# A change to a kernel

A Trainium2 kernel in raw Bass. Each change is traced through the code before it is run; then its result is given, and at the end why.

## The inputs

From the reference program:

~~~python
D_MODEL = 1024
BATCH = 1
SEQ = 256
DEPTH = 1
HEAD_DIM = 64
N_HEADS_MOBA = 8
N_HEADS_SB = 8
D_MOBA = N_HEADS_MOBA * HEAD_DIM
D_SB = N_HEADS_SB * HEAD_DIM
MOBA_BLOCK = 256
MOBA_TOP_K = 3
Q_CHUNK = 128
ROPE_THETA = 500000.0
ROPE_DIM = HEAD_DIM // 4
D_FF = 2816
FFN_RES = 0.5
EPS = 1e-6
D_IN = 3 * D_MOBA + 3 * D_SB + 2 * D_MODEL
NEG = -1e30
DEPTH_2 = 2
CHUNK = 64
N_MEM = 256
A_GROUPS = 4
A_GROUP_DIM = 128
A_WIDTH = A_GROUPS * A_GROUP_DIM
A_BLOCK = 128
FOX_HEADS = 8
FOX_HEAD_DIM = 64
FOX_WIDTH = FOX_HEADS * FOX_HEAD_DIM
Q_BLOCK = 128
POOL_WINDOWS = (2, 4, 8, 16)
POOL_GROUP_DIM = 128
POOL_WIDTH = len(POOL_WINDOWS) * POOL_GROUP_DIM
CONV_WIDTH = 512
CONV_K = 3
MIX_WIDTH = 1024
EVEN_IN = 2 * A_WIDTH + 3 * FOX_WIDTH + FOX_HEADS
ODD_IN = POOL_WIDTH + 3 * CONV_WIDTH
XA_HEADS = 4
XA_HEAD_DIM = 128
XA_WIDTH = XA_HEADS * XA_HEAD_DIM
D_FF_2 = -(-(8 * D_MODEL) // (3 * 256)) * 256
N_EVEN = (DEPTH_2 + 1) // 2
N_ODD = DEPTH_2 // 2
def setup_inputs(seed=0):
    out = dict(first_inputs(seed))
    for name, value in second_inputs(seed + 1).items():
        if name != "x":
            out[name + "_2"] = value
    return out
def setup_inputs(seed=0):
    import zlib
    import numpy as np
    out = dict(_drawn_inputs(seed))
    spreads = {}
    factors = {'b_gate': 8.0,
     'g_xa_2': 8.0,
     'g_mem_2': 5.558,
     'xa_gq_2': 8.0,
     'xa_gk_2': 8.0,
     'e_g_qn_2': 5.912,
     'e_g_kn_2': 5.207,
     'o_s_pool_2': 2.95}
    for name, (base, spread) in spreads.items():
        noise = np.random.default_rng([zlib.crc32(name.encode()), seed]).standard_normal(out[name].shape)
        drawn = base * np.exp(spread * noise) if base else spread * noise
        out[name] = __import__('jax').numpy.asarray(drawn.astype(out[name].dtype))
    for name, factor in factors.items():
        out[name] = (out[name] * factor).astype(out[name].dtype)
    return out
~~~

## The kernel

This version passes the check below. Parts that the changes do not touch are left out, as marked.

~~~python
from contextlib import ExitStack
import numpy as np
import concourse.bass as bass
from concourse import mybir
from concourse.alu_op_type import AluOpType as ALU
F32 = mybir.dt.float32
F32R = mybir.dt.float32r
I32 = mybir.dt.int32
U16 = mybir.dt.uint16
ACT = mybir.ActivationFunctionType
AX = mybir.AxisListType
P = 128
T = 256
NT = T // P
# ... lines 15 to 98 left out
def two_block_kernel(nc, d, out):
    ctx = ExitStack()
    with ctx:
# ... lines 102 to 147 left out
        rsum = sb("rsum", [P, 2, 2])
        rinv = sb("rinv", [P, 2, 2])
# ... lines 150 to 196 left out
        bank = [ctx.enter_context(nc.psum_tensor(f"bank{i}", [P, 512], F32)) for i in range(8)]
# ... lines 198 to 258 left out
        ws_ready = sem("ws_ready")
        gv_in = sem("gv_in")
        ident_in = sem("ident_in")
        wf_high = sem("wf_high")
        wf_low = sem("wf_low")
        pool_chain = sem("pool_chain")
        act_chain = sem("act_chain")
        dve_chain = sem("dve_chain")
        mix_evac_a = sem("mix_evac_a")
        mix_evac_d = sem("mix_evac_d")
        gate_evac = sem("gate_evac")
        sig_done = sem("sig_done")
        mg_ready = sem("mg_ready")
        mgt_psum = sem("mgt_psum")
        mgt_high = sem("mgt_high")
        mgt_low = sem("mgt_low")
        even_evac_a = sem("even_evac_a")
        even_evac_d = sem("even_evac_d")
        sq_done = sem("sq_done")
        hssq_done = sem("hssq_done")
        hr_ready = sem("hr_ready")
        heads_normed = sem("heads_normed")
        f_psum = sem("f_psum")
        f_copied = sem("f_copied")
        f_sum = sem("f_sum")
        f_pre = sem("f_pre")
        f_log = sem("f_log")
        f_ready = sem("f_ready")
        cum_psum = sem("cum_psum")
        aug_ready = sem("aug_ready")
        vn_ready = sem("vn_ready")
        sgu_psum = sem("sgu_psum")
        ya_ready = sem("ya_ready")
        ya_psum = sem("ya_psum")
        ya_high = sem("ya_high")
        ya_low = sem("ya_low")
        fin_in = sem("fin_in")
        mem_in = sem("mem_in")
        memk_evac_a = sem("memk_evac_a")
        memk_evac_d = sem("memk_evac_d")
        memv_evac_a = sem("memv_evac_a")
        memv_evac_d = sem("memv_evac_d")
        band_in = sem("band_in")
        odd_evac_a = sem("odd_evac_a")
        odd_evac_d = sem("odd_evac_d")
        pool_psum = sem("pool_psum")
        pool_evac = [sem("pool_evac_a"), sem("pool_evac_d")]
        yc_psum = sem("yc_psum")
        yc_high = sem("yc_high")
        yc_low = sem("yc_low")
        xg_ready = sem("xg_ready")
        xgt_psum = sem("xgt_psum")
        xgt_evac = [sem("xgt_evac_a"), sem("xgt_evac_d")]
        gbt_psum = sem("gbt_psum")
        yd_ready = sem("yd_ready")
        yd_high = sem("yd_high")
        yd_low = sem("yd_low")
        stored = sem("stored")
        class HeadSems:
            def __init__(self, tag, stick=False, cross=False):
                self.qt_psum = sem(tag + "_qt_psum")
                self.qt_evac_a = sem(tag + "_qt_evac_a")
                if not cross:
                    self.qt_evac_d = sem(tag + "_qt_evac_d")
                self.s_psum = sem(tag + "_s_psum")
                self.s_read = sem(tag + "_s_read")
                self.sm_exp = sem(tag + "_sm_exp")
                self.sm_probs = sem(tag + "_sm_probs")
                self.pt_psum = sem(tag + "_pt_psum")
                self.pt_evac = sem(tag + "_pt_evac")
                self.pv_psum = sem(tag + "_pv_psum")
                self.y_high = sem(tag + "_y_high")
                self.y_low = sem(tag + "_y_low")
                if stick:
                    self.soft_done = sem(tag + "_soft_done")
                    self.arg_done = sem(tag + "_arg_done")
                    self.sb_probs = sem(tag + "_sb_probs")
        mix_at, fox_at = HeadSems("mix", stick=True), HeadSems("fox")
        xa_at = HeadSems("xa", cross=True)
        MIX_HEADS = [("sb", h) for h in range(8)] + [("moba", h) for h in range(8)]
        FOX_HEADS = [("fox", h) for h in range(8)]
        MERGED_BANKS = [6, 7, 0, 1]
        XA_T_BANKS = [6, 3]
        XA_Y_BANKS = [7, 2]
        A_LAG = 3
        QT_BANKS = [6, 6, 4, 4]
        MIX_SCORES = [13, 17, 21, 25, 29, 32, 35, 38]
        MIX_T = [17, 18, 21, 22, 25, 26, 29, 30, 32, 33, 35, 36, 38, 39, 40, 41]
        MIX_PV = [21, 25, 29, 32, 35, 38, 40, 42]
        def head_cols(h):
            return slice(64 * h, 64 * h + 64)
        xv = d["x"][0].rearrange("(t p) c -> p t c", p=P)
        def xt_piece(a, b):
            return d["h_xT"][a * P * T:b * P * T].rearrange("(p k t) -> p k t", p=P, t=T)
        block = ctx.enter_context(nc.Block())
        @block.sync
        def _(sp):
            Z_FREE = {}
            for f, n in ((1, FIRST["branch_moba"] + 1), (2, FIRST["xq0"]), (3, FIRST["xq1"])):
                u = FIRST[f"ffn{f}"]
                Z_FREE[min(v for v in range(u, u + 6) if SLOT[v] >= NRAW)] = n
            def free_raw(u, c=0):
                if not isinstance(c, int):
                    sp.wait_ge(low_done, u - NFFN + 1 + 6 * c)
                    return
                u += 6 * c
                if BEFORE[u] is not None:
                    sp.wait_ge(low_done, BEFORE[u] + 1)
                if u in Z_FREE:
                    sp.wait_ge(units_used, Z_FREE[u])
            def load_square(u, w, k0, n0):
                free_raw(u)
                for j in range(2):
                    sp.dma_start(raws[SLOT[u]][:, 512 * j:512 * j + 512],
                                 w[:, k0 + j, n0:n0 + 512]).then_inc(loaded[SLOT[u]], 16)
            def load_chunk(u, w, n0, kts=KT):
                for i in range(kts // 2):
                    load_square(u + i, w, 2 * i, n0)
            def load_quarters(u, w):
                for i, (kq, h) in enumerate(QUARTERS):
                    free_raw(u + i)
                    for j in range(2):
                        dst = raws[SLOT[u + i]][:, 512 * j:512 * j + 512].rearrange("p (k n) -> p k n", k=2)
                        k0 = 4 * kq + 2 * j
                        sp.dma_start(dst, w[:, k0:k0 + 2, 256 * h:256 * h + 256]).then_inc(loaded[SLOT[u + i]], 16)
            def load_gate_up(u, f, i, chunk, c=0):
                free_raw(u, c)
                dst = raws[SLOT[u]].rearrange("p (k g n) -> p g k n", k=2, g=2)
                for g in range(2):
                    sp.dma_start(dst[:, g], ffn_w[f][g][:, 2 * i:2 * i + 2, bass.ds(FC * chunk, FC)])\
                      .then_inc(loaded[SLOT[u]], 16)
            def load_down(u, f, k, c=0):
                free_raw(u, c)
                for j in range(2):
                    sp.dma_start(raws[SLOT[u]][:, 512 * j:512 * j + 512],
                                 ffn_w[f][2][:, bass.ds(k, 1), 512 * j:512 * j + 512])\
                      .then_inc(loaded[SLOT[u]], 16)
            def load_ffn(f):
                u = FIRST[f"ffn{f}"]
                def load_pass(c):
                    for i in range(4):
                        load_gate_up(u + 4 + i, f, i, c + 1, c)
                    for k in range(2):
                        load_down(u + 8 + k, f, 2 * c + k, c)
                if f == 0:
                    load_front()
                else:
                    for i in range(4):
                        load_gate_up(u + i, f, i, 0)
                    load_pass(0)
                with sp.Fori(1, NFC - 1, 1) as c:
                    load_pass(c)
                for k in range(2):
                    load_down(u + 64 + k, f, 2 * (NFC - 1) + k)
            def load_xt(n, a, b):
                sp.dma_start(xT[:, a:b, :], xt_piece(a, b)).then_inc(xt_in[n], 16)
            def load_front():
                for u in range(EARLY):
                    load_early_unit(u)
                for u in range(3, 5):
                    load_xt(u, 2 * u - 2, 2 * u)
                    for k in range(2):
                        first_half(u, k, slice(0, 512), loaded[SLOT[u]])
                for k in range(2):
                    first_half(5, k, slice(0, 512), loaded[SLOT[5]])
                sp.dma_start(ident[:], d["c_ident"]).then_inc(ident_in, 16)
# ... lines 425 to 482 left out
        def _(pool):
            links = [0]
            def link(ins):
                links[0] += 1
                ins.then_inc(pool_chain, 1)
                pool.wait_ge(pool_chain, links[0])
# ... lines 489 to 493 left out
            def token_rstd(stat, n):
                pool.wait_ge(ssq_done, 2 * (n + 1))
                c = slice(2 * stat, 2 * stat + 2)
                link(pool.tensor_scalar(msq[:, c], ssq[:, c], 1.0 / D, EPS, ALU.mult, ALU.add))
                pool.tensor_tensor(rstd[:, c], msq[:, c], half_neg[:, 0:2], ALU.pow).then_inc(rstd_ready, 1)
            def head_rstd(n, slot, count, width, scaled=False):
                pool.wait_ge(hssq_done, n + 1)
                a, b = (1.0, width * EPS) if scaled else (1.0 / width, EPS)
                link(pool.tensor_scalar(hmsq[:, slot, 0:count], hssq[:, slot, 0:count], a, b, ALU.mult, ALU.add))
# ... lines 503 to 513 left out
            link(pool.tensor_copy(pos_f[:], pos_i[:]))
            for t in range(NT):
                ins = pool.tensor_scalar(ang[:, t, :], invf[:], pos_f[:, t:t + 1], None, ALU.mult)
            link(ins)
            MAGIC = 1.5 * 2.0 ** 23
            for _ in range(2):
                link(pool.tensor_scalar(turn[:], ang[:], float(1.0 / (2.0 * np.pi)), MAGIC, ALU.mult, ALU.add))
                link(pool.tensor_scalar(turn[:], turn[:], MAGIC, None, ALU.subtract))
                link(pool.tensor_copy(turn_h[:], turn[:]))
                link(pool.tensor_tensor(turn_l[:], turn[:], turn_h[:].bitcast(F32), ALU.subtract))
                for part in two_pi_parts():
                    for n_part in (turn_h[:].bitcast(F32), turn_l[:]):
                        link(pool.tensor_scalar(turn_p[:], n_part, part, None, ALU.mult))
                        link(pool.tensor_tensor(ang[:], ang[:], turn_p[:], ALU.subtract))
# ... lines 528 to 584 left out
        def _(act):
            links = [0]
            def link(ins):
                links[0] += 1
                ins.then_inc(act_chain, 1)
                act.wait_ge(act_chain, links[0])
# ... lines 591 to 765 left out
            def scores_step(at, heads, i):
                kind, _ = heads[i]
                act.wait_ge(at.s_read, i + 1)
                if kind == "sb":
                    s = soft[:, i % 2, :]
                    link(act.activation(s, scores[:, i % 2, :], ACT.Abs))
                    link(act.activation(s, s, ACT.Exp, scale=-1.0))
# ... lines 773 to 776 left out
                for t, (a, b) in enumerate(((0, P), (P, 3 * P))):
                    ins = act.activation(probs[:, i % 4, a:b], scores[:, i % 2, a:b], ACT.Exp,
                                         bias=rneg[:, i % 2, t:t + 1], accum_out=rsum[:, i % 2, t:t + 1])
                ins.then_inc(at.sm_exp, 1)
# ... lines 781 to 899 left out
            km_turn(0)
            split(u0 + 7)
            load_tables(EXP_LN_SET)
            evac(u0 + 8, 0, 3, z[:, :, 1, :], even_evac_a)
            act.wait_ge(f_pre, 1)
            link(act.activation(logt[:], logf[:], ACT.Abs))
            link(act.activation(logt[:], logt[:], ACT.Exp, scale=-1.0))
            act.activation(logt[:], logt[:], ACT.Ln, bias=1.0).then_inc(f_log, 1)
            load_tables(GELU_SET)
            split(u0 + 8)
            head_squares(z[:, :, 1, :], ((even_evac_a, 2), (even_evac_d, 2)))
            splits(u0 + 9, 2)
            km_join(0)
            split(u0 + 11)
            evac(u0 + 12, 2, 3, z[:, :, 3, :], even_evac_a, ACT.Gelu_apprx_tanh, (0, 1))
            head_squares(z[:, :, 3, :], ((even_evac_a, 3),))
            def aug_evac(m, g, gain):
                act.wait_ge(fox_at.qt_psum, 4 * m + g + 1)
                copy(augT[0:66, m, 2 * g:2 * g + 2, :], bank[6][0:66, :], vecs[0:66, gain:gain + 1])\
                    .then_inc(fox_at.qt_evac_a, 1)
            q_gain, k_gain = COL["e_g_qn_2"], COL["e_g_kn_2"]
            split(u0 + 12)
            aug_evac(0, 0, q_gain)
            split(u0 + 13)
            aug_evac(0, 2, q_gain)
            split(u0 + 14)
            aug_evac(1, 0, k_gain)
            split(u0 + 15)
            aug_evac(1, 2, k_gain)
            evac(u0 + 16, 4, 3, z[:, :, 2, :], even_evac_a, ACT.Gelu_apprx_tanh, (0, 1))
            load_tables(EXP_SET)
            def memory_high_1(i):
                act.wait_ge(units_used, u0 + 17 + i)
                for k in (2 * i, 2 * i + 1):
                    col = COL["g_mem_2"] + KT + k
                    copy(aTh[:, k, :], memT[:, k, :], vecs[:, col:col + 1]).then_inc(a_high, 1)
            for i in range(4):
                split(u0 + 16 + i)
                if i > 0:
                    memory_high_1(i - 1)
            evac(u0 + 20, 0, 3, z[:, :, 4, :], even_evac_a)
            memory_high_1(3)
            for g in range(2):
                act.wait_ge(ya_psum, g + 1)
                copy(yTh[:, 2 * g:2 * g + 2, :], bank[6 + g][:, :]).then_inc(ya_high, 1)
            for i in range(12):
                split(FIRST["mem_k1"] + i)
                if i == 4:
                    evac(FIRST["mem_k1"] + 4, 2, MEM_STAT, kz[1], memk_evac_a)
                if i == 8:
                    evac(FIRST["mem_v1"] + 4, 0, MEM_STAT, vm[1], memv_evac_a)
                    head_squares(kz[1], ((memk_evac_a, 2), (memk_evac_d, 2)))
                head_steps(fox_at, FOX_HEADS, i, 4)
            splits(FIRST["e_out"] + 4, 4)
            def cross(l):
                at, norm, u = xa_at, 4 + 3 * l, FIRST[f"xq{l}"]
                xt_high(norm, 0)
                xt_high(norm, 1)
                split(u)
                token_ssq(norm, x)
                load_tables(EXP_SET)
                rstd_known(norm)
                for h in range(2):
                    act.wait_ge(units_used, u + 3 + h)
                    c = slice(256 * h, 256 * h + 256)
                    copy(z[:, 0, 0, c], bank[4 - 4 * h][:, 0:256], rs(norm, 0)).then_inc(even_evac_a, 1)
                    head_squares(z[:, :, 0, c], ((even_evac_a, 6 + 2 * l + h), (even_evac_d, 4 + 2 * l + h)), junk[:, 0:512])
                    act.wait_ge(at.qt_psum, 2 * l + h + 1)
                    copy(qTx[:, 2 * h:2 * h + 2, :], bank[6 + h][:, :], vecs[:, COL["xa_gq_2"] + l:COL["xa_gq_2"] + l + 1])\
                        .then_inc(at.qt_evac_a, 1)
                for i in range(7):
                    if 2 <= i < 6:
                        pt_step(at, 4 * l + i - 2, 512, bank[XA_T_BANKS[i % 2]])
                    if i >= 5:
                        split(u + i - 4)
                    if i < 4:
                        act.wait_ge(at.s_read, 4 * l + i + 1)
                        for t in range(NT):
                            ins = act.activation(probs[:, i, T * t:T * t + T], bank[2 + i][:, T * t:T * t + T],
# ... lines 979 to 985 stand in the diff
                splits(u + 3, 3)
            cross(0)
            ffn(2)
            u0, uo = FIRST["o_in"], FIRST["o_out"]
            xt_high(6, 0)
            xt_high(6, 1)
            split(u0)
            token_ssq(6, x)
            splits(u0 + 1, 3)
            rstd_known(6)
            evac(u0 + 4, 0, 6, z[:, :, 0, :], odd_evac_a)
            splits(u0 + 4, 2)
            act.wait_ge(pool_psum, 1)
            copy(poolT[:, 0:2, :], bank[4][:, :]).then_inc(pool_evac[0], 1)
            splits(u0 + 6, 2)
            for g in range(4):
                act.wait_ge(yc_psum, g // 2 + 1)
                copy(yTh[:, g, :], bank[6 + g // 2][:, T * (g % 2):T * (g % 2) + T],
                     vecs[:, COL["o_s_pool_2"] + g:COL["o_s_pool_2"] + g + 1]).then_inc(yc_high, 1)
            evac(u0 + 8, 2, 6, z[:, :, 1, :], odd_evac_a)
            splits(u0 + 8, 2)
            km_join(1)
            splits(u0 + 10, 2)
            evac(u0 + 12, 0, 6, z[:, :, 2, :], odd_evac_a)
            splits(u0 + 12, 3)
            act.wait_ge(xgt_psum, 1)
            copy(xgT[:, 0:2, 2:258], bank[4][:, :]).then_inc(xgt_evac[0], 1)
            split(u0 + 15)
            evac(u0 + 16, 2, 6, z[:, :, 3, :], odd_evac_a)
            splits(uo, 2)
            for g in range(2):
                act.wait_ge(yd_ready, g + 1)
                copy(yTh[:, 4 + 2 * g:6 + 2 * g, :], convT[:, 2 * g:2 * g + 2, :]).then_inc(yd_high, 1)
            splits(uo + 2, 6)
            cross(1)
            ffn(3)
        @block.vector
        def _(dve):
            links = [0]
            def link(ins):
                links[0] += 1
                ins.then_inc(dve_chain, 1)
                dve.wait_ge(dve_chain, links[0])
            def rs(stat, t):
                return rstd[:, 2 * stat + t:2 * stat + t + 1]
            def split(u, c=0):
                u = u + LEAD
                if isinstance(c, int):
                    u, c = u + 6 * c, 0
                    if u >= TOTAL:
                        return
                dve.wait_ge(high_done, u + 1 + 6 * c)
                dve.tensor_tensor(wl[:, u % NSPLIT, :], raws[SLOT[u]],
                                  wh[:, u % NSPLIT, :].bitcast(F32), ALU.subtract).then_inc(low_done, 1)
            def splits(u, n):
                for i in range(n):
                    split(u + i)
            def xt_low_pair(norm, g):
                fill, col = NORM_FILL[norm]
                dve.wait_ge(a_high, 8 * fill + 2 * g + 2)
                for j in range(2):
                    k = 2 * g + j
                    dve.scalar_tensor_tensor(aTl[:, k, :], bank[6 + g % 2][:, T * j:T * j + T],
                                             vecs[:, col + k:col + k + 1], aTh[:, k, :].bitcast(F32),
                                             ALU.mult, ALU.subtract).then_inc(a_low, 1)
            def xt_low(norm, half):
                for g in (2 * half, 2 * half + 1):
                    xt_low_pair(norm, g)
            def hand_over(alpha, banks, ready, done, norm, last_units):
                left = list(last_units)
                def update(half, t, a, b):
                    c = slice(512 * half + a, 512 * half + b)
                    return dve.scalar_tensor_tensor(x[:, t, c], bank[banks[half] + t][:, a:b], alpha, x[:, t, c],
                                                    ALU.mult, ALU.add)
                for half in range(2):
                    if half == 0 and ready[0] == ready[1]:
                        sem_, n = ready[0]
                        dve.wait_ge(sem_, n)
                        for a in (0, T):
# ... lines 1065 to 1159 left out
            def before_hand_over():
                dve.wait_ge(vecs_in, 16)
                col = COL["e_g_qn_2"]
                link(dve.tensor_scalar(vecs[0:64, col:col + 1], vecs[0:64, col:col + 1], 0.125, None, ALU.mult))
                q, k = COL["xa_gq_2"], COL["xa_gk_2"]
                link(dve.tensor_tensor(vecs[:, q:q + 2], vecs[:, q:q + 2], vecs[:, k:k + 2], ALU.mult))
# ... lines 1166 to 1177 left out
            def rotate(m):
# ... lines 1179 to 1191 left out
                link(last)
# ... lines 1193 to 1199 left out
            def scores_step(at, heads, i):
# ... lines 1201 to 1203 left out
                if i >= 2:
# ... lines 1205 to 1207 left out
                    else:
                        n_sb = sum(k == "sb" for k, _ in heads)
                        dve.wait_ge(at.sm_exp, i - 1 - n_sb)
# ... lines 1211 to 1215 left out
                link(ins)
                dve.tensor_reduce(rneg[:, i % 2, 0:1], s[:, 0:P], AX.X, ALU.max, negate=True)
                dve.tensor_reduce(rneg[:, i % 2, 1:2], s[:, P:384], AX.X, ALU.max, negate=True).then_inc(at.s_read, 1)
            def weights_step(at, heads, i):
                kind, _ = heads[i]
                n_sb = sum(k == "sb" for k, _ in heads)
                if kind == "sb":
                    s, q = scores[:, i % 2, :], sp_sum
                    dve.wait_ge(at.soft_done, i + 1)
                    link(dve.scalar_tensor_tensor(q[:, :], s, 0.0, soft[:, i % 2, :], ALU.max, ALU.add))
# ... lines 1226 to 1228 left out
                    link(ins)
                    dve.tensor_tensor(s, s, csum[:, :], ALU.subtract).then_inc(at.arg_done, 1)
                    return
                dve.wait_ge(at.sm_exp, i + 1 - n_sb)
                link(dve.reciprocal(rinv[:, i % 2, :], rsum[:, i % 2, :]))
                for t, (a, b) in enumerate(((0, P), (P, 384))):
                    ins = dve.tensor_scalar(probs[:, i % 4, a:b], probs[:, i % 4, a:b], rinv[:, i % 2, t:t + 1], None, ALU.mult)
                ins.then_inc(at.sm_probs, 1)
# ... lines 1237 to 1302 left out
            def merge(n):
                a, b = slice(512 * n, 512 * n + 512), slice(D + 512 * n, D + 512 * n + 512)
                dve.wait_ge(units_used, FIRST["branch_moba"] + 2 + 2 * n)
                for t in range(NT):
                    link(dve.tensor_tensor(gates[:, t, a], gates[:, t, a], bank[4 - 4 * n + t][:, :], ALU.mult))
# ... lines 1308 to 1400 left out
            split(u0 + 12)
            aug_evac(0, 1, q_gain)
            split(u0 + 13)
            aug_evac(0, 3, q_gain)
            v3 = z[:, :, 3, :]
            link(head_scale(3, 2, 4, v3, by_heads(v3, 4)))
            split(u0 + 14)
            aug_evac(1, 1, k_gain)
            dve.wait_ge(gv_in, 16)
            for t in range(NT):
                ins = dve.tensor_tensor(v3[:, t, :], v3[:, t, :], gvB, ALU.mult)
            ins.then_inc(vn_ready, 1)
            split(u0 + 15)
            aug_evac(1, 3, k_gain)
            def memory_low_1(i):
                for k in (2 * i, 2 * i + 1):
                    col = COL["g_mem_2"] + KT + k
                    dve.wait_ge(a_high, 8 * MEM1_FILL + k + 1)
                    dve.scalar_tensor_tensor(aTl[:, k, :], memT[:, k, :], vecs[:, col:col + 1],
                                             aTh[:, k, :].bitcast(F32), ALU.mult, ALU.subtract).then_inc(a_low, 1)
            splits(u0 + 16, 2)
            memory_low_1(0)
            split(u0 + 18)
            memory_low_1(1)
            dve.wait_ge(sgu_psum, 1)
            dve.wait_ge(even_evac_a, 4)
            for t in range(NT):
                for g in range(4):
                    c = slice(P * g, P * g + P)
                    ins = dve.scalar_tensor_tensor(z[:, t, 2, c], bank[2 + t][:, c],
                                                   vecs[:, COL["e_b_s_2"] + g:COL["e_b_s_2"] + g + 1], z[:, t, 2, c],
                                                   ALU.add, ALU.mult)
                ins.then_inc(ya_ready, 1)
            split(u0 + 19)
            memory_low_1(2)
            evac(u0 + 20, 0, 3, z[:, :, 4, :], even_evac_d)
            memory_low_1(3)
            for g in range(2):
                dve.wait_ge(ya_high, g + 1)
                dve.tensor_tensor(yTl[:, 2 * g:2 * g + 2, :], bank[6 + g][:, :], yTh[:, 2 * g:2 * g + 2, :].bitcast(F32),
                                  ALU.subtract).then_inc(ya_low, 1)
            for i in range(12):
                if i > 0:
                    split(FIRST["mem_k1"] + i - 1)
                if i == 4:
                    evac(FIRST["mem_k1"] + 4, 2, MEM_STAT, kz[1], memk_evac_d)
                if i == 8:
                    evac(FIRST["mem_v1"] + 4, 0, MEM_STAT, vm[1], memv_evac_d)
                head_steps(fox_at, FOX_HEADS, i, 4)
                if i == 9:
                    head_sums(4, 3, 4)
            split(FIRST["e_out"] + 3)
            head_scale(4, 3, 4, kz[1], by_heads(kz[1], 4)).then_inc(heads_normed, 1)
            splits(FIRST["e_out"] + 4, 2)
            split(FIRST["e_out"] + 6)
            hand_over_units("e_out", 7, 8, [2, 0], 4)
            def cross(l):
                at, norm, u = xa_at, 4 + 3 * l, FIRST[f"xq{l}"]
                split(u)
                dve.wait_ge(rstd_ready, RSTD_ORDER[norm] + 1)
                def q_pair(h):
                    dve.wait_ge(units_used, u + 3 + h)
                    dve.tensor_scalar(z[:, 1, 0, 256 * h:256 * h + 256], bank[5 - 4 * h][:, 0:256], rs(norm, 1), None, ALU.mult)\
                       .then_inc(even_evac_d, 1)
                def q_sums(h):
                    head_sums(5 + 2 * l + h, h, 2, junk[:, 0:512])
                q_pair(0)
                q_sums(0)
                q_pair(1)
                for i in range(7):
                    if i == 1:
                        q_sums(1)
                    if i < 4:
                        dve.wait_ge(at.s_psum, 4 * l + i + 1)
                        link(dve.tensor_reduce(rmax[:, i % 2, :], bank[2 + i][:, :].rearrange("p (t m) -> p t m", t=NT),
                                               AX.X, ALU.max))
                        dve.wait_ge(hr_ready, 6 + 2 * l + i // 2)
                        dve.scalar_tensor_tensor(rneg[:, i % 2, :], rmax[:, i % 2, :], -1.0,
                                                 hr[:, i // 2, 0:4].rearrange("p (t h) -> p h t", t=NT)[:, i % 2, :],
# ... lines 1480 to 1491 stand in the diff
                        dve.wait_ge(at.y_high, 4 * l + j + 1)
                        dve.tensor_tensor(yTl[:, j, :], bank[XA_Y_BANKS[j % 2]][:, 0:T], yTh[:, j, :].bitcast(F32),
                                          ALU.subtract).then_inc(at.y_low, 1)
                splits(u + 3, 2)
                hand_over_units(f"xo{l}", 3, 4, [0, 4], norm + 1, 3)
            cross(0)
            ffn(2, x_ready, 6)
            u0, uo = FIRST["o_in"], FIRST["o_out"]
            dve.memset(xgT[:, :, 0:2], 0.0)
            splits(u0, 4)
            dve.wait_ge(rstd_ready, RSTD_ORDER[6] + 1)
            evac(u0 + 4, 0, 6, z[:, :, 0, :], odd_evac_d)
            splits(u0 + 4, 2)
            dve.wait_ge(pool_psum, 2)
            dve.tensor_copy(poolT[:, 2:4, :], bank[5][:, :].rearrange("p (g t) -> p g t", g=2)).then_inc(pool_evac[1], 1)
            splits(u0 + 6, 2)
            evac(u0 + 8, 2, 6, z[:, :, 1, :], odd_evac_d)
            for g in range(4):
                dve.wait_ge(yc_high, 2 * (g // 2) + 2)
                dve.scalar_tensor_tensor(yTl[:, g, :], bank[6 + g // 2][:, T * (g % 2):T * (g % 2) + T],
                                         vecs[:, COL["o_s_pool_2"] + g:COL["o_s_pool_2"] + g + 1],
                                         yTh[:, g, :].bitcast(F32), ALU.mult, ALU.subtract).then_inc(yc_low, 1)
            splits(u0 + 8, 4)
            evac(u0 + 12, 0, 6, z[:, :, 2, :], odd_evac_d)
            dve.wait_ge(odd_evac_a, 3)
            dve.wait_ge(odd_evac_d, 3)
            dve.tensor_tensor(z[:, :, 1, :], z[:, :, 1, :], z[:, :, 2, :], ALU.mult).then_inc(xg_ready, 1)
            splits(u0 + 12, 3)
            dve.wait_ge(xgt_psum, 2)
            dve.tensor_copy(xgT[:, 2:4, 2:258], bank[5][:, :].rearrange("p (b t) -> p b t", b=2)).then_inc(xgt_evac[1], 1)
            dve.wait_ge(xgt_evac[0], 1)
            dve.wait_ge(xgt_evac[1], 1)
            def tap(b, j):
                return vecs[:, COL["o_conv_w_2"] + 4 * j + b:COL["o_conv_w_2"] + 4 * j + b + 1]
            for b in range(4):
                ins = dve.tensor_scalar(convT[:, b, :], xgT[:, b, 0:T], tap(b, 0), None, ALU.mult)
            link(ins)
            for j in (1, 2):
                for b in range(4):
                    ins = dve.scalar_tensor_tensor(convT[:, b, :], xgT[:, b, j:j + T], tap(b, j), convT[:, b, :], ALU.mult, ALU.add)
                link(ins)
            evac(u0 + 16, 2, 6, z[:, :, 3, :], odd_evac_d)
            split(u0 + 15)
            splits(uo, 2)
            for g in range(2):
                dve.wait_ge(gbt_psum, g + 1)
                dve.tensor_tensor(convT[:, 2 * g:2 * g + 2, :], convT[:, 2 * g:2 * g + 2, :],
                                  bank[6 + g][:, :].rearrange("p (b t) -> p b t", b=2), ALU.mult).then_inc(yd_ready, 1)
            for g in range(2):
                dve.wait_ge(yd_high, g + 1)
                dve.tensor_tensor(yTl[:, 4 + 2 * g:6 + 2 * g, :], convT[:, 2 * g:2 * g + 2, :],
                                  yTh[:, 4 + 2 * g:6 + 2 * g, :].bitcast(F32), ALU.subtract).then_inc(yd_low, 1)
            splits(uo + 2, 5)
            hand_over_units("o_out", 7, 8, [0, 2], 7)
            cross(1)
            ffn(3, x_ready, None)
        @block.tensor
        def _(pe):
            def tok(t):
                return slice(P * t, P * t + P)
            def products(dst, lh, ll, w_hi, w_lo, start, stop):
                pe.matmul(dst, lh, w_hi, start=start, stop=False)
                pe.matmul(dst, lh, w_lo, start=False, stop=False)
                return pe.matmul(dst, ll, w_hi, start=False, stop=stop)
            def square(u, k0, lh, ll, banks, start, stop, c=0, halfway=None):
                pe.wait_ge(low_done, u + 1 + 6 * c)
                order = [(j, t) for j in range(2) for t in range(NT)]
                for j, t in order:
                    if (j, t) == (1, 0) and halfway is not None:
                        halfway()
                    w = slice(512 * j, 512 * j + 512)
                    ins = products(bank[banks + t][:, :], lh[:, k0 + j, tok(t)], ll[:, k0 + j, tok(t)],
                                   wh[:, u % NSPLIT, w], wl[:, u % NSPLIT, w], start and j == 0, stop and j == 1)
                ins.then_inc(units_used, 1)
            def early_unit(u, banks, k0):
                for k in range(2):
                    pe.wait_ge(first_high if k == 0 else high_done, u + 1)
                    if k0 + k == 0:
                        pe.wait_ge(x0_high, 1)
# ... lines 1571 to 1711 left out
            def transpose_probs(at, heads, i):
# ... lines 1713 to 1715 left out
                else:
                    pe.wait_ge(at.sm_probs, i + 1 - n_sb)
# ... lines 1718 to 1855 left out
                        ins = pe.matmul(bank[2 + t][:, tok(g)], wsT[:, g, :], z[:, t, 3, tok(g)], start=True, stop=True)
                ins.then_inc(sgu_psum, 1)
            pe.wait_ge(memk_evac_a, 1)
            pe.wait_ge(memk_evac_d, 1)
            chunk(u0 + 4, 0, before={1: forget_sum})
            pe.wait_ge(memv_evac_a, 1)
            pe.wait_ge(memv_evac_d, 1)
            chunk(u0 + 8, 2, before={2: cumulate})
            even_evacuated(1, 1)
            chunk(u0 + 12, 4, before={1: lambda: aug_t(0, (0, 1)), 2: lambda: aug_t(0, (2, 3)),
                                      3: lambda: aug_t(1, (0, 1))})
            even_evacuated(2, 2)
            chunk(u0 + 16, 0, before={0: lambda: aug_t(1, (2, 3)), 2: spatial})
            for i in range(12):
                if i == 0:
                    pe.wait_ge(even_evac_a, 4)
                    pe.wait_ge(fox_at.qt_evac_a, 4)
                    pe.wait_ge(fox_at.qt_evac_d, 4)
                    scores(fox_at, FOX_HEADS, (0,))
                    pe.wait_ge(ya_ready, 2)
                    for g in range(2):
                        transposes(bank[6 + g], lambda j, t: z[:, t, 2, tok(2 * g + j)]).then_inc(ya_psum, 1)
                if i < 4:
                    pe.wait_ge(a_low, 8 * MEM1_FILL + 2 * i + 2)
                    square(FIRST["mem_k1"] + i, 2 * i, aTh, aTl, 2, i == 0, i == 3)
                elif i < 8:
                    if i == 4:
                        even_evacuated(5, 3)
                    square(FIRST["mem_v1"] + i - 4, 2 * (i - 4), aTh, aTl, 0, i == 4, i == 7)
                else:
                    if i == 8:
                        pe.wait_ge(memk_evac_a, 2)
                        pe.wait_ge(memk_evac_d, 2)
                        pe.wait_ge(ya_low, 2)
                    if i == 10:
                        pe.wait_ge(memv_evac_a, 2)
                        pe.wait_ge(memv_evac_d, 2)
                    out_unit("e_out", OUT_8, i - 8, [2, 0])
                if i == 3:
                    pe.wait_ge(ya_low, 2)
                if i == 4:
                    even_evacuated(5, 3)
                if i > 0:
                    head_steps(fox_at, FOX_HEADS, i, lambda kind: z[:, :, 4, :], False)
            for i in range(4, 8):
                pe.wait_ge(fox_at.y_low, 2 * OUT_8[i][1] - 2)
                out_unit("e_out", OUT_8, i, [2, 0], halfway=(lambda: xt_half(4, 0)) if i == 7 else None)
            def cross(l):
                at, norm, u = xa_at, 4 + 3 * l, FIRST[f"xq{l}"]
                fill = 8 * NORM_FILL[norm][0]
                def q_transposes(h):
                    even_evacuated(6 + 2 * l + h, 4 + 2 * l + h)
                    transposes(bank[6 + h], lambda j, t: z[:, t, 0, tok(2 * h + j)]).then_inc(at.qt_psum, 1)
                for i, (kq, h) in enumerate(QUARTERS):
                    if i == 1:
                        xt_half(norm, 1)
                    pe.wait_ge(low_done, u + i + 1)
                    for k in range(4):
                        if h == 0:
                            pe.wait_ge(a_low, fill + 4 * kq + k + 1)
                        if i == 3 and k == 2:
                            q_transposes(0)
                        w = slice(256 * k, 256 * k + 256)
                        for t in range(NT):
                            ins = products(bank[4 - 4 * h + t][:, 0:256], aTh[:, 4 * kq + k, tok(t)], aTl[:, 4 * kq + k, tok(t)],
                                           wh[:, (u + i) % NSPLIT, w], wl[:, (u + i) % NSPLIT, w],
                                           kq == 0 and k == 0, kq == 1 and k == 3)
                    ins.then_inc(units_used, 1)
                for i in range(7):
                    if i == 1:
                        q_transposes(1)
                    if i < 4:
                        if i == 0:
                            pe.wait_ge(km_joined, l + 1)
                            pe.wait_ge(at.qt_evac_a, 2 * l + 1)
                        if i == 2:
                            pe.wait_ge(at.qt_evac_a, 2 * l + 2)
                        for t in range(NT):
                            ins = pe.matmul(bank[2 + i][:, T * t:T * t + T], qTx[:, i, tok(t)], kTm[l][:, i, :],
                                            start=True, stop=True)
# ... lines 1936 to 1946 stand in the diff
                    if 3 <= i:
                        j = i - 3
                        pe.wait_ge(at.pt_evac, 4 * l + j + 1)
                        if j >= 2:
                            pe.wait_ge(at.y_low, 4 * l + j - 1)
                        for k in range(2):
                            ins = pe.matmul(bank[XA_Y_BANKS[j % 2]][:, 0:T], vm[l][:, k, tok(j)], probsT[:, j % 2, T * k:T * k + T],
                                            start=k == 0, stop=k == 1)
                        ins.then_inc(at.pv_psum, 1)
                    if i >= 5:
                        if i == 5:
                            pe.wait_ge(at.y_low, 4 * l + 2)
                        out_unit(f"xo{l}", OUT_4, i - 5, [0, 4])
                pe.wait_ge(at.y_low, 4 * l + 4)
                out_unit(f"xo{l}", OUT_4, 2, [0, 4])
                out_unit(f"xo{l}", OUT_4, 3, [0, 4], halfway=lambda: xt_half(norm + 1, 0))
            cross(0)
            ffn(2, 6)
            u0 = FIRST["o_in"]
            def odd_evacuated(n):
                pe.wait_ge(odd_evac_a, n)
                pe.wait_ge(odd_evac_d, n)
            def pool():
                odd_evacuated(1)
                pe.wait_ge(band_in, 32)
                for g in range(4):
                    b, a = bank[4 + g // 2], T * (g % 2)
                    pe.matmul(b[:, a:a + T], z[:, 0, 0, tok(g)], band[:, g, 0:T], start=True, stop=False)
                    ins = pe.matmul(b[:, a + P:a + T], z[:, 1, 0, tok(g)], band[:, g, T:], start=False, stop=True)
                    if g % 2:
                        ins.then_inc(pool_psum, 1)
            def pool_maps():
                pe.wait_ge(pool_evac[0], 1)
                pe.wait_ge(pool_evac[1], 1)
                for g in range(4):
                    ins = pe.matmul(bank[6 + g // 2][:, T * (g % 2):T * (g % 2) + T], wpool[:, g, :], poolT[:, g, :], start=True, stop=True)
                    if g % 2:
                        ins.then_inc(yc_psum, 1)
            def blocks_t(src, first, done):
                for g in range(2):
                    transposes(bank[first + g], lambda j, t: src[:, t, tok(2 * g + j)]).then_inc(done, 1)
            def gated_input():
                pe.wait_ge(xg_ready, 1)
                blocks_t(z[:, :, 1, :], 4, xgt_psum)
            chunk(u0, 0, a_ready(6), before={1: lambda: xt_half(6, 1)})
            chunk(u0 + 4, 2, before={1: pool, 3: pool_maps})
            chunk(u0 + 8, 0)
            odd_evacuated(2)
            chunk(u0 + 12, 2, before={2: gated_input})
            for i in range(8):
                if i == 0:
                    odd_evacuated(3)
                    pe.wait_ge(yc_low, 4)
                if i == 1:
                    odd_evacuated(4)
                    blocks_t(z[:, :, 3, :], 6, gbt_psum)
                if i >= 4:
                    pe.wait_ge(yd_low, OUT_8[i][1] - 1)
                out_unit("o_out", OUT_8, i, [0, 2], halfway=(lambda: xt_half(7, 0)) if i == 7 else None)
            cross(1)
            ffn(3, None)
RSTD_ORDER = {0: 0, 1: 1, 2: 2, 9: 3, 10: 4, 3: 5, 4: 6, 5: 7, 6: 8, 7: 9, 8: 10}
INPUTS = ["x", "positions", "ffn1_w_gate", "ffn1_w_up", "ffn1_w_down", "w_in", "b_gate",
          "w_branch_moba", "w_branch_sb", "w_out", "ffn2_w_gate", "ffn2_w_up", "ffn2_w_down",
          "final_norm", "mem_2", "xa_wq_2", "xa_wkv_2", "xa_wo_2",
          "w_gate_2", "w_up_2", "w_down_2", "e_w_in_2", "e_b_f_2", "e_g_v_2",
          "e_w_out_2", "o_w_in_2", "o_w_pool_2", "o_w_out_2"]
def k_tiles(a):
    return a.reshape(-1, P, a.shape[-1]).transpose(1, 0, 2)
def host_layouts(inputs):
    vecs = []
    for name, count in ROWS:
        rows = np.asarray(inputs[name], np.float32).reshape(count, -1)
        cols = np.ones((P, count), np.float32)
        cols[0:rows.shape[1], :] = rows.T
        vecs.append(cols)
    xT = k_tiles(inputs["x"][0].T)
    pieces = [np.ascontiguousarray(xT[:, a:b, :]).reshape(-1) for a, b in XT_PIECES]
    gu = np.stack([k_tiles(inputs[name]) for name in ("ffn1_w_gate", "ffn1_w_up")], axis=2)
    first = [[gu[:, 2 * i + k, :, FC * c:FC * c + FC].reshape(P, 2 * FC) for k in range(2)] for c, i in FRONT[0:6]]
# ... lines 2027 to 2043 left out
~~~

## The check

Each version is built for the chip and then run in the instruction-level simulator with its race detector on. The run must end, and the outputs must be finite and agree with the reference within bounds. A version can fail by a data race, a semaphore race, a deadlock, NaN or inf, wrong values, a read of memory that it has not written, or a refusal by the build. The simulator fills memory that was never written with NaN and refuses most reads of bytes that still belong to an earlier tile.

## Change 1, to the kernel above

~~~diff
--- before.py
+++ after.py
@@ -979,7 +979,7 @@
                                                  ACT.Exp, bias=rneg[:, i % 2, t:t + 1],
                                                  scale=hr[:, i // 2, 2 * t + i % 2:2 * t + i % 2 + 1],
                                                  accum_out=rsum[:, i % 2, t:t + 1])
-                        ins.then_inc(at.sm_exp, 1)
+                            ins.then_inc(at.sm_exp, 1)
                     if 3 <= i:
                         act.wait_ge(at.pv_psum, 4 * l + i - 2)
                         copy(yTh[:, i - 3, :], bank[XA_Y_BANKS[(i - 3) % 2]][:, 0:T]).then_inc(at.y_high, 1)
@@ -1480,12 +1480,11 @@
                                                  ALU.mult, ALU.mult).then_inc(at.s_read, 1)
                     if 1 <= i < 5:
                         j = i - 1
-                        dve.wait_ge(at.sm_exp, 4 * l + j + 1)
-                        link(dve.reciprocal(rinv[:, j % 2, :], rsum[:, j % 2, :]))
                         for t in range(NT):
+                            dve.wait_ge(at.sm_exp, 8 * l + 2 * j + t + 1)
+                            link(dve.reciprocal(rinv[:, j % 2, t:t + 1], rsum[:, j % 2, t:t + 1]))
                             p = probs[:, j, T * t:T * t + T]
-                            ins = dve.tensor_scalar(p, p, rinv[:, j % 2, t:t + 1], None, ALU.mult)
-                        ins.then_inc(at.sm_probs, 1)
+                            dve.tensor_scalar(p, p, rinv[:, j % 2, t:t + 1], None, ALU.mult).then_inc(at.sm_probs, 1)
                     if i >= 5:
                         split(u + i - 4)
                     for j in {4: (0, 1), 5: (2,), 6: (3,)}.get(i, ()):
@@ -1936,11 +1935,11 @@
                         ins.then_inc(at.s_psum, 1)
                     if 2 <= i < 6:
                         j = i - 2
-                        pe.wait_ge(at.sm_probs, 4 * l + j + 1)
                         if j >= 2:
                             pe.wait_ge(at.pt_evac, 4 * l + j - 1)
-                        for k in range(2):
-                            for t in range(NT):
+                        for t in range(NT):
+                            pe.wait_ge(at.sm_probs, 8 * l + 2 * j + t + 1)
+                            for k in range(2):
                                 ins = pe.transpose(bank[XA_T_BANKS[j % 2]][:, T * k + P * t:T * k + P * t + P],
                                                    probs[:, j, T * t + P * k:T * t + P * k + P], ident[:])
                         ins.then_inc(at.pt_psum, 1)
~~~

### Trace

**1. The diff, hunk by hunk.**
- Hunk 1 (ACT, `cross`): `ins.then_inc(at.sm_exp, 1)` moves into the `t` loop, giving two increments of `xa_sm_exp` per head. It touches `probs`, `rsum` and score banks 2 to 5.
- Hunk 2 (DVE, `cross`): the wait on `sm_exp`, the reciprocal and the increment of `sm_probs` move into the `t` loop. The reciprocal narrows from `[P, 2]` to `[P, 1]`. It touches `rinv`, `rsum`, `probs`, `dve_chain`.
- Hunk 3 (PE, `cross`): `sm_probs` is waited on per `t`, after the `pt_evac` wait. The loops swap to `t` outer, `k` inner. It touches banks `XA_T_BANKS = [6, 3]`.

**2. Counts on `sm_exp`.** ACT runs i = 0..3 with t = 0, 1, which is 8 increments per `cross`.
- DVE waits for `8 * l + 2 * j + t + 1`. For l=0 this is 1, 2 at j=0; 3, 4 at j=1; 7, 8 at j=3. For l=1 it is 9 up to 16.
- The k-th increment is head (k-1)//2, t (k-1)%2, so each wait names its own activation.
- Do other waiters use the old counts? The waits in `scores_step` and `weights_step` use the `at` handed to them. `xa_at` is a separate `HeadSems("xa", cross=True)`, and the printed `cross` bodies use `sm_exp` only in these places. All increments come from ACT, whose queue is strict FIFO. The counts agree.

**3. Counts on `sm_probs`.** DVE increments once per (j, t), again 8 per `cross`. PE waits for `8 * l + 2 * j + t + 1`: 1, 2, then 3, 4, up to 8, then 9 to 16. One engine increments it and there is one kind of waiter. No mismatch.

**4. DVE scalars.** `link(dve.reciprocal(rinv[:, j % 2, t:t + 1], ...))` increments `dve_chain` and waits for it before the `tensor_scalar` reads `rinv`. The Trainium skill's VectorE page warns that a same-engine read of a fresh `[P,1]` statistic is stale without a semaphore; this link supplies one for each t. The operands are SBUF `[P, 1]` and `[P, 256]` fp32, legal for VectorE.

**5. Reuse of `rsum`.** Could ACT overwrite `rsum[:, j % 2, :]` for head j+2 before DVE has read it? ACT's head j+2 waits for `s_read` at `4 * l + j + 3`. DVE raises that in trip i = j+2, after trip j+1 has run both linked reciprocals of head j. The slot is safe.

**6. Transpose destinations.** Column start is `T * k + P * t`, with width 128.
- Old order: (k0,t0)=0, (k0,t1)=128, (k1,t0)=256, (k1,t1)=384.
- New order: 0, 256, 128, 384.
- The four are disjoint and none accumulates onto another, so the swap alone does not alter values. `pt_psum` still fires after the last one.

**7. Who else holds those banks?** Scores of head i are written to `bank[2 + i]`, so head 1's scores fill bank 3: columns 0:256 for t=0 and 256:512 for t=1. Transposes of j=1 go to `XA_T_BANKS[1]`, which is also bank 3. Which line frees bank 3 of head 1's scores before PE writes there at i=3?
- The DVE reads them in the row max, which finishes under `link` before `s_read`, hence before any head 1 exponential. That reader is done.
- ACT reads `bank[2 + i][:, T * t:T * t + T]` in two activations, t=0 and then t=1.
- Before the change, PE waited for `sm_probs` at `4 * l + 2`. DVE raised it only after `sm_exp` at `4 * l + 2`, which fired after the t=1 activation of head 1. So both ACT reads of bank 3 were ahead of PE's first write.

**8. The same path after the change, l=0, j=1.** PE at i=3 issues head 3's scores into bank 5, then skips the `pt_evac` wait because j < 2.
- With t=0 it waits for `sm_probs` >= 3. DVE raises 3 after `dve.wait_ge(at.sm_exp, 3)`, the linked reciprocal of column 0 and one `tensor_scalar`.
- `sm_exp` = 3 is head 1, t=0. The t=1 activation of head 1 raises 4 and may still be running.
- PE then writes bank 3 columns 0:128 (k=0) and 256:384 (k=1). The t=1 activation reads bank 3 columns 256:512. Columns 256:384 are in both.

**9. Does another line order them?**
- PE's earlier waits in the `for i in range(7)` loop of this `cross`: at i=0 `km_joined` and `qt_evac_a`, at i=1 `q_transposes(1)`, at i=2 `qt_evac_a` and `sm_probs` up to 2. They cover at most head 0's exponentials. The PV wait on `pt_evac` at i=3 comes after the transposes.
- DVE's trip i=2 before raising 3 waits for `s_psum` 3 (from PE), `hr_ready` (from Pool), `sm_exp` 3 and its own chain. None follows ACT's t=1 activation of head 1.
- The time DVE spends on reciprocal and multiply is not an order. So nothing orders ACT's read against PE's write. The PSUM page also has a TensorE write and a ScalarE read on one bank and quadrant collide, so even columns 0:128 conflict.

**10. Other banks.**
- j=0 writes bank 6, whose q-transpose copy was awaited through `qt_evac_a` 2l+1.
- j=2 and j=3 wait for `pt_evac`.
- PV of j=1 writes bank 2, with head 0's scores; `sm_probs` 2 already covers both of its exponentials.
- `out_unit` into banks 4 and 5 comes at i=5 or later, after `sm_probs` 8.
- Only bank 3 at j=1 is exposed, once per `cross`.

**11. Weighing.** The counts, scalars and column layout hold, and no wait cycle is formed: each new wait has an earlier independent increment. The old single wait also guarded bank 3 against ACT's second read, and the split wait for t=0 drops that guard. The forecast is a data race on bank 3 between ACT's head 1, t=1 exponential and PE's transpose for j=1, t=0, first in `cross(0)`. Wrong values could follow only if the timing happened to overlap, so the missing order ranks first.

Verdict before the run: it fails with a data race (chance of passing: 5 in 100).

### Result

The version failed with a data race.

~~~text
PsumBankConflict: PSUM bank conflict (core 0): PE WRITE(bank3) and the earlier Activation READ(bank3) both use PSUM bank 3, partitions 0-31, and nothing orders them: the earlier instruction is Activation instruction #595 and engine PE is only synchronized with Activation instructions through #594.
Prior Instruction I-2242 : ACT Activation out=[dt.float32@sb_probs_set+768:[[2048, 128], [1, 256]], dt.float32@sb_rsum_set+3:[[4, 128], [1, 1]]] in=[dt.float32@bank3_set+256:[[512, 128], [1, 256]], dt.float32@sb_rneg_set+3:[[4, 128], [1, 1]], dt.float32@sb_hr_set+3:[[64, 128], [1, 1]], 0] func=ActivationFunctionType.Exp  update:S[xa_sm_exp]++1
Current Instruction I-7180 :  PE Matmult wait:S[xa_sm_probs]>=3 out=[dt.float32@bank3_set:[[512, 128], [1, 128]]] in=[dt.float32@sb_ident_set:[[128, 128], [1, 128]], dt.float32@sb_probs_set+512:[[2048, 128], [1, 128]]] start_tensor_calc=True stop_tensor_calc=True is_transpose=True tile_size=(128, 128) tile_position=(0, 0) 
~~~

## Trying a fix

Steps 7 to 9 found it: I-2242 is head 1's t=1 exponential reading bank 3, I-7180 the j=1, t=0 transpose let through by `xa_sm_probs` at 3. The repair orders PE after increment `8 * l + 4` of `sm_exp`, only where bank 3 needs it.

~~~diff
--- before.py
+++ after.py
@@ -1938,4 +1938,6 @@
                         if j >= 2:
                             pe.wait_ge(at.pt_evac, 4 * l + j - 1)
+                        if j == 1:
+                            pe.wait_ge(at.sm_exp, 8 * l + 4)
                         for t in range(NT):
                             pe.wait_ge(at.sm_probs, 8 * l + 2 * j + t + 1)
~~~

Increment 4, or 12 in `cross(1)`, belongs to head 1's t=1 activation, the last ACT read of bank 3 before the transposes. ACT raises the later counts in order, so the extra waiter is no semaphore race. That activation needs nothing from PE's trip 3, so no wait cycle forms. The other heads keep their split waits. What remains is a fault in a left-out line or one hidden by the first stop. Chance of passing: 92 in 100.

The patched version passed the check.

The run confirms that ordering PE after `sm_exp` at `8 * l + 4` removes the conflict, which was reported in `cross(0)`, and that none is found in `cross(1)` either; the patched version was not run on a chip. The patch cures the fault with a real order. It gives up the overlap of head 1's t=0 transposes with its t=1 exponential. The other heads keep theirs, and the printed lines show no second place to mend.

## Why change 1 failed

The deciding rule, in the message and on the Trainium skill's PSUM page, is that two engines must be ordered per bank and quadrant, whichever columns they touch. The first pair reported conflicts by bank alone; the k=1 transpose that follows would also overwrite columns that the activation reads. In the passing kernel `sm_probs` at `4 * l + 2` followed both exponentials. On a chip an overlap raises `PSUM_COLLISION` and can corrupt the read (not run).

The trace in hindsight. Step 8 decided it, with step 9 ruling out any other order; both hold. Step 10's "`out_unit` into banks 4 and 5" rests on the left-out `OUT_4` and `out_unit`; the printed call shows only the list [0, 4]. The result bears out step 9's statement that even columns 0:128 conflict. The patched version passed with one wait added for j=1, which agrees with step 10's finding that only bank 3 at j=1 was exposed.

To carry over. When one wait is split into per-half waits, list every access the whole wait was ordering, including reads of any part of a PSUM bank that the waiting engine is about to write, and check that the first half's count, or another wait, still orders those that conflict with what runs behind it.
